# A change to a kernel

A Trainium2 kernel in raw Bass. Each change is traced through the code before it is run; then its result is given, and at the end why.

## The inputs

From the reference program:

~~~python
D_MODEL = 1024
BATCH = 1
SEQ = 512
DEPTH = 2
DEC_BATCH = 8
DEC_SEQ = 16
PAST_LEN = 1024
CHUNK = 64
A_HEADS = 16
A_HEAD_DIM = 64
A_WIDTH = A_HEADS * A_HEAD_DIM
A_DECAY_RANK = 64
A_ICLR_RANK = 64
A_GATE_RANK = 128
A_COLS = 3 * A_WIDTH + A_DECAY_RANK + A_ICLR_RANK + A_GATE_RANK
A_GN_EPS = 64e-5
B_HEADS = 4
B_KEY_DIM = 256
B_VAL_DIM = 512
B_QK_WIDTH = B_HEADS * B_KEY_DIM
B_V_WIDTH = B_HEADS * B_VAL_DIM
B_COLS = 2 * B_QK_WIDTH + 2 * B_V_WIDTH
GATE_COLS = 2 * D_MODEL
IN_COLS = A_COLS + B_COLS + GATE_COLS
FFN_HIDDEN = 4 * D_MODEL
ROPE_BASE = 10000.0
NORM_EPS = 1e-6
kernel_name = 'hybrid_rwkv7_retention_streaming_encoder_step'
_drawn_inputs = setup_inputs
def setup_inputs(seed: int = 0) -> dict:
    key = jax.random.key(seed)
    ks = jax.random.split(key, 32)
    f32 = jnp.float32
    def nrm(i, shape, scale):
        return jax.random.normal(ks[i], shape, f32) * scale
    return {
        'x_prompt': nrm(0, (BATCH, SEQ, D_MODEL), 1.0),
        'x_sample': nrm(1, (DEC_BATCH, DEC_SEQ, D_MODEL), 1.0),
        'state_shift': nrm(2, (DEPTH, DEC_BATCH, A_COLS), 1.0),
        'state_rwkv': nrm(3, (DEPTH, DEC_BATCH, A_HEADS, A_HEAD_DIM, A_HEAD_DIM), 0.3),
        'state_ret': nrm(4, (DEPTH, DEC_BATCH, B_HEADS, B_KEY_DIM, B_VAL_DIM), 0.3),
        'c_prompt': nrm(5, (BATCH, D_MODEL), 1.0),
        'c_sample': nrm(6, (DEC_BATCH, D_MODEL), 1.0),
        'ada_w': nrm(7, (DEPTH, D_MODEL, 6 * D_MODEL), 0.5 * D_MODEL ** -0.5),
        'ada_b': nrm(8, (DEPTH, 6 * D_MODEL), 0.02),
        'norm_pre': 1.0 + nrm(9, (DEPTH, 2, D_MODEL), 0.02),
        'norm_post': 1.0 + nrm(10, (DEPTH, 2, D_MODEL), 0.02),
        'w_in': nrm(11, (DEPTH, D_MODEL, IN_COLS), D_MODEL ** -0.5),
        'a_mu': jax.random.uniform(ks[12], (DEPTH, A_COLS), f32, 0.0, 1.0),
        'a_w0': jax.random.uniform(ks[13], (DEPTH, A_WIDTH), f32, -6.0, -1.0),
        'a_w2': nrm(14, (DEPTH, A_DECAY_RANK, A_WIDTH), 0.1),
        'a_a0': nrm(15, (DEPTH, A_WIDTH), 0.1),
        'a_a2': nrm(16, (DEPTH, A_ICLR_RANK, A_WIDTH), 0.5 * A_ICLR_RANK ** -0.5),
        'a_g2': nrm(17, (DEPTH, A_GATE_RANK, A_WIDTH), A_GATE_RANK ** -0.5),
        'a_kk': 0.85 + nrm(18, (DEPTH, A_WIDTH), 0.05),
        'a_ka': 1.0 + nrm(19, (DEPTH, A_WIDTH), 0.05),
        'a_rk': nrm(20, (DEPTH, A_HEADS, A_HEAD_DIM), 0.1),
        'a_ln_w': 1.0 + nrm(21, (DEPTH, A_WIDTH), 0.02),
        'a_ln_b': nrm(22, (DEPTH, A_WIDTH), 0.02),
        'w_branch_a': nrm(23, (DEPTH, A_WIDTH, D_MODEL), A_WIDTH ** -0.5),
        'w_branch_b': nrm(24, (DEPTH, B_V_WIDTH, D_MODEL), B_V_WIDTH ** -0.5),
        'w_out': nrm(25, (DEPTH, D_MODEL, D_MODEL), D_MODEL ** -0.5),
        'w_ffn_up': nrm(26, (DEPTH, D_MODEL, FFN_HIDDEN), D_MODEL ** -0.5),
        'w_ffn_down': nrm(27, (DEPTH, FFN_HIDDEN, D_MODEL), FFN_HIDDEN ** -0.5),
    }
def setup_inputs(seed=0):
    import zlib
    import numpy as np
    out = dict(_drawn_inputs(seed))
    spreads = {}
    factors = {'norm_post': 4.794, 'a_ln_w': 8.0, 'a_ln_b': 8.0}
    for name, (base, spread) in spreads.items():
        noise = np.random.default_rng([zlib.crc32(name.encode()), seed]).standard_normal(out[name].shape)
        drawn = base * np.exp(spread * noise) if base else spread * noise
        out[name] = __import__('jax').numpy.asarray(drawn.astype(out[name].dtype))
    for name, factor in factors.items():
        out[name] = (out[name] * factor).astype(out[name].dtype)
    return out
~~~

## The kernel

This version passes the check below. Parts that the changes do not touch are left out, as marked.

~~~python
import numpy as np
import concourse.bass as bass
from concourse import mybir
from contextlib import ExitStack
F32 = mybir.dt.float32
F32R = mybir.dt.float32r
ACT = mybir.ActivationFunctionType
ALU = mybir.AluOpType
D = 1024
DEPTH = 2
SEQ, DEC_B, DEC_T, PAST = 512, 8, 16, 1024
TOK = SEQ + DEC_B * DEC_T
HALF = TOK // 2
NBLK = TOK // 128
PB = SEQ // 128
KD = D // 128
A_COLS, B_COLS = 3328, 6144
A_T = A_COLS // 128
# ... lines 19 to 25 left out
NSTREAM = 1 + DEC_B
SCR = 20508
C_ID, C_BD, C_ONE = 0, 128, 256
C_SU, C_SUS, C_IU, C_IUS = 384, 512, 640, 768
C_LC = 896
C_HM = C_LC + 64 * LEVELS
C_EP = C_HM + 2
# ... lines 33 to 39 stand in the diff
K_QD = K_MS + RH * 128
K_KP = K_QD + RH * DEC_T
K_KS = K_KP + RH * PB
NC2 = K_KS + RH * 2
def shape_constants():
# ... lines 45 to 58 left out
        at = C_LC if lv == 0 else C_LC + 64 + 64 * lv
# ... lines 60 to 66 left out
    reset = np.ones(TOK, np.float32)
    reset[0:SEQ:128] = 0
    reset[SEQ::DEC_T] = 0
# ... lines 70 to 75 stand in the diff
    ang = (inv.astype(np.float32)[:, None] * pos[None, :]).astype(np.float32).astype(np.float64)
    k[:, K_COS:K_COS + TOK], k[:, K_SIN:K_SIN + TOK] = np.cos(ang), np.sin(ang)
# ... lines 78 to 93 left out
FILLS = ["fa"] + [f"f{p}" for p in range(PAIRS)] + ["fz"]
OWN_TILES = dict(zip(FILLS, [2] + [7] * (PAIRS - 1) + [10, 3]))
POINTS = {"in": 2, "v": 1, "s": 1, "y": 1, "x": 1, "t": 1, "z": 1, "lt": 0, "la": 2, "lb": 2, "uw": 2, "ca": 1, "cb": 1, "pre": 1, "post": 2, "end": 99}
def filler(l, name):
    g = number_jobs()[0][l, name]
    first = sum(OWN_TILES[n] for n in FILLS[:FILLS.index(name)])
# ... lines 100 to 103 left out
def jobs_of_layer():
    jobs = [("lora", 2, 8, "a"), ("rkv0", 3, 8, "a")]
    jobs += [(n, OWN_TILES[n] + 3 * (n[1].isdigit() and int(n[1]) < PAIRS - 1), 8, "a") for n in FILLS]
    jobs.append(("ba", 8, 8, "v"))
    for h in range(RH):
        jobs.append((f"bb{h}", 8, 4, "v"))
    jobs.append(("out", 8, 8, "v"))
    for f in range(8):
        jobs.append((f"up{f}", 4, 8, "a"))
        jobs.append((f"down{f}", 8, 4, "v"))
    return jobs
# ... lines 115 to 129 left out
STAGES = {
# ... lines 131 to 149 left out
    "ac_rt": [f"a{i}" for i in range(8)] + ["sd0", "sd1", "e0", "sd2", "e1", "sd3", "e2", "e3", "hi0", "hi1", "hi2", "sq4", "sd4", "sp0", "e4",
# ... lines 151 to 156 stand in the diff
    out = []
    for j in range(5):
        out += [f"hx{tag}.{j}"] * (j < 4) + [f"h{tag}.{j - 1}"] * (j > 0)
    return out
def count_marks(head, tail):
    out = []
    for l in range(DEPTH):
        out += [(l, n) for n in head(l)]
        out += [(l, n) for n in tail(l)]
# ... lines 166 to 179 stand in the diff
    PEV, VEV, ACV = marks_pe(), marks_ve(), marks_ac()
    def freed(g, by):
        return FREED_BY[:g].count(by)
    with ExitStack() as ctx:
        def sb(name, cols, dt=F32):
            return ctx.enter_context(nc.sbuf_tensor(name, [128, cols], dt))
        def sem(name):
            return ctx.enter_context(nc.semaphore(name))
# ... lines 188 to 190 left out
        c1 = sb("c1", NC1)
        par = sb("par", 162)
        mod = sb("mod", 48 * NSTREAM)
        mulp = sb("mulp", 4 * 8 * NSTREAM)
        nsh = sb("nsh", A_T * NSTREAM)
# ... lines 196 to 201 stand in the diff
            return buf[:].rearrange("p (t n) -> p t n", n=n)
# ... lines 203 to 206 left out
        ident, bones, ones = c1[:, C_ID:C_ID + 128], c1[:, C_BD:C_BD + 128], c1[:, C_ONE:C_ONE + 128]
        MOD = mod[:].rearrange("p (t s) -> p t s", s=NSTREAM)
        MUL = mulp[:].rearrange("p (w t s) -> p w t s", w=4, s=NSTREAM)
        NSH = nsh[:].rearrange("p (t s) -> p t s", s=NSTREAM)
        PSH = psh[:].rearrange("p (t s) -> p t s", s=DEC_B)
        P_ADA, P_PRE, P_POST, P_MU = 0, 48, 64, 80
        P_W0, P_A0, P_KK, P_KA, P_RK, P_LW, P_LB = (106 + 8 * i for i in range(7))
        def cut(at, cols, n=None):
            v = scr[:, at:at + cols]
# ... lines 216 to 222 stand in the diff
        RS, at3 = cut(at3, TOK)
# ... lines 224 to 230 stand in the diff
        RR, at = cut(at, 2 * TOK, TOK)
        KR2 = [cut(2 * TOK, 2 * d, d)[0] for d in (2 * TOK, 3 * TOK)]
        lam, at = cut(at, TOK)
        cu, at = cut(at, TOK)
        t1, at = cut(at, TOK)
        BO, at = cut(at, 2 * TOK, TOK)
        yb, at = cut(at, TOK)
        sc, at = cut(at, 2 * NBLK * 512)
# ... lines 239 to 245 left out
        XTF, at = cut(at, 2 * NBLK * 128, 128)
        TOKB, at = cut(at, NBLK * 512, 128)
        Z_, at = cut(at, 2 * NBLK * 64, 64)
        WT, at = cut(at, PB * 128, 128)
        U, at = cut(at, NBLK * 128, 128)
        T1 = U.rearrange("p t (q n) -> p (t q) n", n=64)
        SS, at = cut(at, 64)
        SSF, at = cut(at, 64)
        SPO, at = cut(at, 128)
        SU, at = cut(at, 128)
        PCS, at = cut(at, 2 * DEC_B, DEC_B)
        FP, at = cut(at, 2 * PB, PB)
        EM, at = cut(at, 2 * PB, PB)
        MID, at = cut(at, PB)
        KR, at = cut(at, 2 * NBLK, 2)
        GR, at = cut(at, 2 * NBLK, 2)
        assert at <= SCR - 2 * TOK, at
        ZT, _ = cut(SCR - 2 * TOK, 2 * TOK, TOK)
        RAW = acc[:, 0:3 * TOK].rearrange("p (t n) -> p t n", n=TOK)
        SN = acc[:, 3 * TOK:3 * TOK + 512].rearrange("p (b n) -> p b n", n=128)
        QK, at = cut(0, 4 * TOK, TOK)
        VY, at = cut(at, 4 * TOK, TOK)
        SG, at = cut(at, 4 * TOK, TOK)
        VT, at = cut(at, NBLK * RV, RV)
        KP, at = cut(at, PB * RK, RK)
        PT, at = cut(at, 1280 + 128)
        YT, at = cut(at, 3 * RV, RV)
        SR, at = cut(at, 3 * 1024, 1024)
        C2, at = cut(at, 2 * TOK + 652 + DEC_T)
# ... lines 275 to 279 left out
        RQ = lw[:, 1920:1920 + NBLK + 1]
# ... lines 281 to 287 stand in the diff
        pe_mark, ve_mark, ac_mark = sem("pe_mark"), sem("ve_mark"), sem("ac_mark")
        stage_sem = {n: sem(n) for n in STAGES}
        gate_first = [sem("gate_first0"), sem("gate_first1")]
        ya_hi, ya_lo, gate_in = sem("ya_hi"), sem("ya_lo"), [sem("gate_in0"), sem("gate_in1")]
        ve_order, ac_order = sem("ve_order"), sem("ac_order")
        w_in = [sem("w_in0"), sem("w_in1")]
        hi_done, lo_done, mm_done = sem("hi_done"), sem("lo_done"), sem("mm_done")
        psum_read_a, psum_read_v = sem("psum_read_a"), sem("psum_read_v")
        tmp_used, relu_done, sq_done, up_sq = sem("tmp_used"), sem("relu_done"), sem("sq_done"), sem("up_sq")
        const_in, par_in, ada_in, x_in, ret_in, rw_in, lw_in, m_in, x_back = (
            sem("const_in"), sem("par_in"), [sem("ada_in0"), sem("ada_in1")], sem("x_in"), sem("ret_in"), sem("rw_in"),
            sem("lw_in"), sem("m_in"), sem("x_back"))
# ... lines 300 to 305 stand in the diff
            sem("x_out"), sem("m_out"), sem("rw_out"), sem("sh_out"), sem("y_out"), sem("kp_out"))
        zero_done = sem("zero_done")
# ... lines 308 to 319 left out
        up_v = io["w_ffn_up"].rearrange("l (k p) (c n) -> l c p k n", p=128, n=128)
        down_v = io["w_ffn_down"].rearrange("l (f k p) (c n) -> l f c p k n", p=128, k=4, n=128)
# ... lines 322 to 328 stand in the diff
            if name == "rkv0":
# ... lines 330 to 334 left out
            if name in FILLS:
                _, kind, i = filler(l, name)[i]
# ... lines 337 to 349 left out
        def job_tiles(eng, l, name, tile, peel=0):
            g0 = START[l, name]
            n = dict((j[0], j[1]) for j in jobs_of_layer())[name]
            if n < 8 or name in FILLS or name == "ba":
                for i in range(n):
                    tile(g0 + i, i, (g0 + i) % 2)
                return
            for i in range(peel):
                tile(g0 + i, i, (g0 + i) % 2)
            with eng.Fori(peel // 2, n // 2) as turn:
                for s in range(2):
                    tile(turn * 2 + (g0 + s), turn * 2 + s, (g0 + s) % 2)
# ... lines 362 to 364 left out
        def part_of(l, name, emit, each=1):
            tiles_, units = units_in(name)
            at_ = [0]
            def point(where):
                count = POINTS[where if where in POINTS else where.rstrip("0123456789")] * each
# ... lines 370 to 378 left out
        def wait_mark(eng, which, *key):
            s_, v_ = {"pe": (pe_mark, PEV), "ve": (ve_mark, VEV), "ac": (ac_mark, ACV)}[which]
            eng.wait_ge(s_, v_[key])
# ... lines 382 to 384 left out
        def _(sp):
            def load_tile(l, name):
                kt = dict((j[0], j[2]) for j in jobs_of_layer())[name]
                def tile(g, i, s):
                    if isinstance(g, int) and g - 4 in spilled:
                        f, place = spilled[g - 4]
                        sp.wait_ge(psum_read_a, freed(g - 3, "a"))
                        sp.dma_start(scratch["z"][place], ZT[:, f % 2]).then_inc(z_out[f % 2], 16)
                    if not isinstance(g, int) or g >= 2:
                        sp.wait_ge(lo_done, g - 1)
                    if name == "ba" and i >= 2:
                        sp.wait_ge(psum_read_v, freed(g - 1, "v"))
                        sp.dma_start(ZT[:, i % 2], scratch["z"][GATE0 + i]).then_inc(gate_in[i % 2], 16)
                    sp.dma_start(WR[:, s, 0:kt], weight_of(l, name, i)).then_inc(w_in[s], 16)
                job_tiles(sp, l, name, tile, 4 if name[0] == "b" else 2)
# ... lines 400 to 405 left out
            sp.dma_start(c1[:], io["const1"]).then_inc(const_in, 16)
# ... lines 407 to 433 stand in the diff
                    src = io[nm][l]
                    src = src.rearrange("a b -> (a b)") if len(src.shape) == 2 else src
                    n = src.shape[0] // 128
                    po.dma_start(PR[r0:r0 + n, col:col + 128], src.rearrange("(t n) -> t n", n=128)).then_inc(par_in, 16)
                po.dma_start(lw[0:64, 0:D], io["a_w2"][l]).then_inc(lw_in, 16)
                po.dma_start(lw[64:128, 0:D], io["a_a2"][l]).then_inc(lw_in, 16)
                po.dma_start(lw[:, D:2 * D], io["a_g2"][l]).then_inc(lw_in, 16)
                if l:
                    wait_mark(po, "ve", l - 1, "x2")
                    wait_mark(po, "pe", l - 1, "ffn")
                po.dma_start(SHR[0:DEC_B, :], io["state_shift"][l]).then_inc(shr_in, 16)
                if l == 0:
                    wait_mark(po, "ac", 0, "x4")
# ... lines 447 to 520 left out
                for t in range(KD):
                    po.wait_ge(psum_read_v, freed(START[l, f"bb{RH - 1}"] + t, "v"))
                    po.dma_start(MS[:, t], scratch["m"][:, t]).then_inc(m_in, 16)
# ... lines 524 to 538 stand in the diff
            def mark(ins, *key):
                mark_n[0] += 1
                assert PEV[key] == mark_n[0], (key, mark_n)
                ins.then_inc(pe_mark, 1)
            def mm(out, lhsT, rhs, start=True, stop=True):
                return pe.matmul(out, lhsT, rhs, start=start, stop=stop, skip_group_check=True)
            def tr(out, in_):
                n = in_.shape[0]
                return pe.transpose(out, in_, c1[0:n, C_ID:C_ID + n])
# ... lines 548 to 550 left out
                    pe.wait_ge(psum_read_v, freed(g, "v"))
# ... lines 552 to 558 stand in the diff
                def operand(k, part):
# ... lines 560 to 581 left out
                def tile(g, i, s):
                    if parts and isinstance(i, int) and i < 2:
                        return
                    pe.wait_ge(lo_done, g + 1)
                    if not isinstance(i, int) or i >= 2:
                        pe.wait_ge(psum_read_a if by == "a" else psum_read_v, i + (freed(g0, by) - 1))
                    elif behind:
                        psum_clear(g - 1)
                    for k in range(kt):
                        if name[:2] == "do" and isinstance(i, int) and i == 0:
# ... lines 592 to 598 stand in the diff
                        last = mm(ps[:, bank + hf, 0:HALF], mat, src[:, i, HALF * hf:HALF * hf + HALF], i == 0, i == n - 1)
# ... lines 600 to 614 left out
            def units_of(l, name, each=1):
                g0, units = START[l, name], units_in(name)[1]
# ... lines 617 to 975 left out
            def norm_sums(l, name, wait, src):
                for j in range(4):
                    wait_mark(pe, "ac", l, f"{wait}.{j}")
                    for i in (2 * j, 2 * j + 1):
                        for hf in range(2):
                            last = mm(ps[:, hf, 0:HALF], ones, src[:, i, HALF * hf:HALF * hf + HALF], i == 0, i == KD - 1)
# ... lines 982 to 998 stand in the diff
                    for b in range(NBLK):
                        if b == 4:
                            wait_mark(pe, "ac", l, "x0")
                        for k in range(KD):
                            last = tr(ps[:, 2 * (b % 4) + k // 4, 128 * (k % 4):128 * (k % 4) + 128], XR[:, b, 128 * k:128 * k + 128])
# ... lines 1004 to 1032 stand in the diff
                pe.wait_ge(lw_in, 48 * (l + 1))
                point = units_of(l, "fa")
# ... lines 1035 to 1042 left out
                point("end")
                wait_stage(pe, "ac_ch", PAIRS * l + PAIRS - 1, "sout")
# ... lines 1045 to 1062 stand in the diff
            for b in range(NBLK):
                if b == 4:
                    wait_mark(pe, "ac", DEPTH - 1, "o0")
# ... lines 1066 to 1069 left out
        def _(ac):
            mark_n, order_n = [0], [0]
            def do(out, in_, f=ACT.Copy, **kw):
                order_n[0] += 1
                ac.activation(out, in_, f, **kw).then_inc(ac_order, 1)
                ac.wait_ge(ac_order, order_n[0])
            def mark(*key):
                mark_n[0] += 1
                assert ACV[key] == mark_n[0], (key, mark_n)
                ac.sem_inc(ac_mark, 1)
            def split(g, s, kt):
                ac.wait_ge(w_in[s], (g - s) * 8 + 16)
# ... lines 1082 to 1088 stand in the diff
                    par_ = i % 2 if isinstance(i, int) else (s - g0) % 2
                    if FREED_BY[g0] == "a":
# ... lines 1091 to 1096 left out
                        else:
                            if i + t0 >= 2:
                                ac.wait_ge(tmp_used, i + t0 - 1)
# ... lines 1100 to 1112 stand in the diff
                        split(g + 2, s, KT[g + 2])
# ... lines 1114 to 1116 left out
            def job_tiles_ve(eng, l, name, tile):
                g0 = START[l, name]
# ... lines 1119 to 1156 left out
            def evictions_of(l, name):
                tiles_ = filler(l, name)
                def beside(i, q):
                    if q == 3:
                        g, kind, o = tiles_[i]
                        if kind == "rkv":
                            ac.wait_ge(mm_done, g + 1)
                            ac.activation(halves(RAW[:, o]), two_banks(0), ACT.Copy).then_inc(psum_read_a, 1)
                        else:
                            f = l * SPILLED + o
                            if f >= 2:
                                ac.wait_ge(z_out[f % 2], 16 * (f // 2))
                            ac.wait_ge(mm_done, g + 1)
                            fn = ACT.Sigmoid if o >= Z_ALL else ACT.Silu if o % 12 >= 8 else ACT.Copy
                            ac.activation(halves(ZT[:, f % 2]), two_banks(0), fn).then_inc(psum_read_a, 1)
                        split_next(g, g % 2)
# ... lines 1173 to 1175 left out
                def beside(i, q):
                    if q == units - 1:
                        split_next(g0 + i, (g0 + i) % 2)
# ... lines 1179 to 1317 left out
            def retention(l, h):
# ... lines 1319 to 1416 left out
                point("end")
# ... lines 1418 to 1450 stand in the diff
                gemm(l, "lora")
                wait_mark(ac, "ve", l, "lora")
# ... lines 1453 to 1468 left out
                for t in range(4, 8):
                    wait_stage(ac, "ve_gn", PAIRS * l + t, "ya")
                    do(H[0][:, t], ACC[:, t])
                    ac.sem_inc(ya_hi, 1)
                for h in range(RH):
                    retention(l, h)
                gemm(l, f"bb{RH - 1}")
                for j in range(4):
# ... lines 1477 to 1498 stand in the diff
                mark(DEPTH - 1, f"o{b}")
        @block.vector
        def _(ve):
# ... lines 1502 to 1508 left out
            stt = lambda o, a, s, b, o0, o1: after(ve.scalar_tensor_tensor(o, a, s, b, o0, o1))
            MUL_, ADD, SUB = ALU.mult, ALU.add, ALU.subtract
            def mark(*key):
                mark_n[0] += 1
                assert VEV[key] == mark_n[0], (key, mark_n)
                ve.sem_inc(ve_mark, 1)
# ... lines 1515 to 1524 left out
            def gemm(l, name, beside=None):
                g0 = START[l, name]
# ... lines 1527 to 1546 left out
                def both(g, i, s):
                    tile(g, i, s)
                    split_next(g, s)
                    if beside:
                        beside(i)
# ... lines 1552 to 1563 left out
            def variance(l, tag, pe_name):
                wait_mark(ve, "pe", l, pe_name)
# ... lines 1566 to 1569 left out
            def by_stream(a):
# ... lines 1571 to 1578 stand in the diff
                        tt(S1[:, two], X[:, two], RS[:, None, :].to_broadcast([128, 2, TOK]), MUL_)
                        tt(by_stream(S1[:, two]), by_stream(S1[:, two]), of_stream(MUL[:, 2 * w, two]), MUL_)
                        tt(by_stream(S1[:, two]), by_stream(S1[:, two]), of_stream(MOD[:, 24 * w + 2 * j:24 * w + 2 * j + 2]), ADD)
                        mark(l, f"hx{tag}.{j}")
                    if j:
                        wait_mark(ve, "ac", l, f"hi{tag}.{j - 1}")
                        two = slice(2 * j - 2, 2 * j)
                        tt(H[1][:, two], S1[:, two], H[0][:, two].bitcast(F32), SUB)
                        mark(l, f"h{tag}.{j - 1}")
# ... lines 1588 to 1611 left out
            def low_parts_of(l, name):
                tiles_ = filler(l, name)
                def beside(i, q):
                    if q == 1 and to_split:
                        g = to_split.pop()
                        split_next(g, g % 2)
                    if q == 3:
                        to_split.append(tiles_[i][0])
# ... lines 1620 to 1847 left out
            def retention(l, h):
# ... lines 1849 to 1941 left out
                point("end")
            split(0, 0, 8)
# ... lines 1944 to 1958 stand in the diff
                token_shift(ZL[:, 1], 25, t1)
                mark(l, "lora")
# ... lines 1961 to 1985 left out
                ve.wait_ge(m_in, 32 * KD * (l + 1))
# ... lines 1987 to 1991 left out
                for j in range(4):
# ... lines 1993 to 1995 left out
                    mark(l, f"mg{j}")
                    if j:
# ... lines 1998 to 2009 stand in the diff
        'w_branch_a', 'w_branch_b', 'w_out', 'w_ffn_up', 'w_ffn_down']
_OUTS = [(1, SEQ, D), (DEC_B, DEC_T, D), (DEPTH, 1, A_COLS), (DEPTH, 1, 16, 64, 64), (DEPTH, 1, RH, RK, RV),
         (DEPTH, DEC_B, A_COLS), (DEPTH, DEC_B, 16, 64, 64), (DEPTH, DEC_B, RH, RK, RV)]
def program(nc, shapes):
    io = {n: nc.dram_tensor(f"in_{n}_dram", s, F32, kind="ExternalInput").ap() for n, s in shapes.items()}
    outs = [nc.dram_tensor(f"out_{i}_dram", s, F32, kind="ExternalOutput").ap() for i, s in enumerate(_OUTS)]
# ... lines 2016 to 2027 left out
~~~

## The check

Each version is built for the chip and then run in the instruction-level simulator with its race detector on. The run must end, and the outputs must be finite and agree with the reference within bounds. A version can fail by a data race, a semaphore race, a deadlock, NaN or inf, wrong values, a read of memory that it has not written, or a refusal by the build. The simulator fills memory that was never written with NaN and refuses most reads of bytes that still belong to an earlier tile.

## Change 1, to the kernel above

~~~diff
--- before.py
+++ after.py
@@ -33,7 +33,8 @@
 C_RM = C_EP + 2
 C_PM = C_RM + TOK
 C_EPS = C_PM + 128
-NC1 = C_EPS + 1
+C_SEL = C_EPS + 1
+NC1 = C_SEL + NSTREAM
 K_COS, K_SIN = 0, TOK
 K_MW = 2 * TOK
 K_MS = K_MW + RH * SEQ
@@ -70,6 +71,7 @@
     c[:, C_RM:C_RM + TOK] = reset
     c[:, C_PM:C_PM + 128] = i[:, None] % 64 == i[None, :] % 64
     c[:, C_EPS] = EPS
+    c[:, C_SEL:C_SEL + NSTREAM] = i[:, None] % 32 == np.arange(NSTREAM)[None, :]
     k = np.zeros((128, NC2), np.float32)
     inv = np.float32(10000.0) ** (-np.linspace(0.0, 1.0, RK // 2, dtype=np.float32))
     pos = np.concatenate([np.arange(SEQ), PAST + np.tile(np.arange(DEC_T), DEC_B)]).astype(np.float32)
@@ -151,6 +153,14 @@
                                             "hi3", "sp1", "hi4"],
     "ve_ro": ["rope"],
 }
+ADA_N = 256
+ADA_LAYER = 6 * D // ADA_N
+ADA_FIRST = 2 * D // ADA_N
+ADA_OUT = (0, 0, 2, 2, 2, 2, 2, 2)
+ADA_SUMS, ADA_POST, ADA_PRE = 1, 5, 1
+ADA_FFN = (0, 3, 3, 3, 3, 3, 3, 3)
+ADA_AHEAD = ADA_FIRST + sum(ADA_OUT)
+assert ADA_AHEAD + ADA_SUMS + ADA_POST + ADA_PRE + sum(ADA_FFN) == 2 * ADA_LAYER
 def four(name):
     return [f"{name}.{j}" for j in range(4)]
 def pre_marks(tag):
@@ -166,14 +176,14 @@
     assert len(set(out)) == len(out)
     return {k: n + 1 for n, k in enumerate(out)}
 def marks_pe():
-    return count_marks(lambda l: ["par", "ct"] + [f"x{b}" for b in range(NBLK)] * (l == 0) + ["shr", "n0"],
+    return count_marks(lambda l: ["par"] + (["ct"] + [f"x{b}" for b in range(NBLK)]) * (l == 0) + ["shr", "n0"],
                        lambda l: ["nsh", "mix", "n1", "ffn"] + [f"o{b}" for b in range(NBLK)] * (l == DEPTH - 1))
 def marks_ve():
-    return count_marks(lambda l: ["mod", "var0"] + pre_marks("0") + ["lora"],
+    return count_marks(lambda l: ["var0"] + pre_marks("0") + ["lora"],
                        lambda l: ["mg0", "mg1", "ms0", "mg2", "ms1", "mg3", "ms2", "ms3", "varm"] + four("xm") + ["x1", "var1"] + pre_marks("1") + ["varf"] + four("xf") + ["x2"])
 def marks_ac():
-    return count_marks(lambda l: ["silu", "par", "ct"] + [f"x{b}" for b in range(NBLK)] * (l == 0) + ["mod"] + four("sq0") + ["sd0"] + four("hi0") + ["lora"],
-                       lambda l: ["mh0", "mh1", "mh2", "mh3", "nsh"] + four("sqm") + ["sdm"] + four("sq1") + ["sd1"] + four("hi1") + four("sqf") + ["sdf"] + [f"o{b}" for b in range(NBLK)] * (l == DEPTH - 1))
+    return count_marks(lambda l: ["silu"] * (l == 0) + ["par"] + (["ct"] + [f"x{b}" for b in range(NBLK)]) * (l == 0) + four("sq0") + ["sd0", "mod"] + four("hi0") + ["lora"],
+                       lambda l: ["mh0", "mh1", "mh2", "mh3", "nsh"] + ["mod1"] * (l == 0) + four("sqm") + ["sdm"] + four("sq1") + ["sd1"] + four("hi1") + ["mod2"] * (l == 0) + four("sqf") + ["sdf"] + [f"o{b}" for b in range(NBLK)] * (l == DEPTH - 1))
 def build(nc, io, outs, scratch):
     START, FREED_BY, KT = number_jobs()
     TILES = len(FREED_BY)
@@ -196,6 +206,7 @@
         psh = sb("psh", A_T * DEC_B)
         lw = sb("lw", 2 * D)
         acc = sb("acc", KD * TOK)
+        ct = sb("ct", 8 * 32)
         scr = sb("scr", SCR)
         ps = ctx.enter_context(nc.psum_tensor("ps", [128, 8, 512], F32))
         def tiles(buf, n=TOK):
@@ -216,7 +227,6 @@
             return (v.rearrange("p (t n) -> p t n", n=n) if n else v), at + cols
         X, at = cut(0, KD * TOK, TOK)
         S1, at = cut(at, KD * TOK, TOK)
-        AW, _ = cut(at, 2 * 4096)
         XR, at2 = cut(at, NBLK * D, D)
         TM, at3 = cut(at, 2 * TOK, TOK)
         FT, at3 = cut(at3, 2 * TOK, TOK)
@@ -224,7 +234,21 @@
         at4 = 2 * KD * TOK + 8192
         PR, at4 = cut(at4, 256)
         CR, at4 = cut(at4, D)
-        CT, at4 = cut(at4, 8 * NSTREAM, NSTREAM)
+        CT = ct[:].rearrange("p (k n) -> p k n", n=32)
+        AWS, at4 = cut(2 * KD * TOK + 3200, 2 * KD * ADA_N, KD * ADA_N)
+        NSR, at4 = cut(at4, 7 * 128)
+        TM0, _ = cut(2 * KD * TOK, KD * ADA_N)
+        assert at4 <= 2 * KD * TOK + 8192
+        ROW, _ = cut(SCR - 2 * ADA_N, 2 * ADA_N, ADA_N)
+        def first_tile(n):
+            at_ = KD * ADA_N * (n % 5)
+            if n % 5 < 2:
+                return acc[:, at_:at_ + KD * ADA_N]
+            return (AWS[:, 1], AWS[:, 0], TM0)[n % 5 - 2]
+        def turned_bank(m):
+            return 7 if ADA_AHEAD <= m < ADA_LAYER else 6
+        def ada_tile(m):
+            return (first_tile(m) if m < ADA_FIRST else AWS[:, m % 2]).rearrange("p (k n) -> p k n", n=ADA_N)
         ZL, at = cut(0, 2 * TOK, TOK)
         kk, at = cut(at, TOK)
         ic, at = cut(at, TOK)
@@ -281,7 +305,6 @@
         HEAD_CONSTS = ((0, K_MW, SEQ), (512, K_MS, 128), (640, K_QD, DEC_T), (656, K_KP, PB), (660, K_KS, 2))
         H_MW, H_MS, H_QD, H_KP, H_KS = (C2[:, 2 * TOK + a:2 * TOK + a + n] for a, _, n in HEAD_CONSTS)
         cosT, sinT = C2[:, 0:TOK], C2[:, TOK:2 * TOK]
-        NSR, _ = cut(2 * KD * TOK + 3200, A_COLS)
         SHR, _ = cut(KD * TOK, A_COLS)
         MS, _ = cut(2 * KD * TOK, KD * TOK, TOK)
         G1, _ = cut(KD * TOK, KD * TOK, TOK)
@@ -300,6 +323,7 @@
         sr_in = [sem(f"sr_in{i}") for i in range(3)]
         sr_out = [sem(f"sr_out{i}") for i in range(3)]
         shr_in = sem("shr_in")
+        ada_first, ct_zero = [sem(f"ada_first{n}") for n in range(ADA_FIRST)], sem("ct_zero")
         ada_used, ada_row, ada_turned = sem("ada_used"), sem("ada_row"), sem("ada_turned")
         z_out, qk_in, vg_in, sg_in = [sem("z_out0"), sem("z_out1")], sem("qk_in"), sem("vg_in"), sem("sg_in")
         x_out, m_out, rw_out, sh_out, y_out, kp_out = (
@@ -322,7 +346,7 @@
         ba_v = io["w_branch_a"].rearrange("l (k p) (c n) -> l c p k n", p=128, n=128)
         bb_v = io["w_branch_b"].rearrange("l (f k p) (c n) -> l f c p k n", p=128, k=4, n=128)
         out_v = io["w_out"].rearrange("l (k p) (c n) -> l c p k n", p=128, n=128)
-        ada_v = io["ada_w"].rearrange("l (k p) (c n) -> l c p k n", p=128, n=512)
+        ada_v = io["ada_w"].rearrange("l (k p) (c n) -> l c p k n", p=128, n=ADA_N)
         def weight_of(l, name, i):
             if name == "lora":
                 return w_in_v[l, 24 + i]
@@ -407,27 +431,30 @@
             sp.dma_start(XR[:, 0:PB], io["x_prompt"][0].rearrange("(b p) n -> p b n", p=128)).then_inc(x_in, 16)
             sp.dma_start(XR[:, PB], io["x_sample"].rearrange("b t n -> (b t) n")).then_inc(x_in, 16)
             for l in range(DEPTH):
-                load_tile(l, "lora")
-                if l:
-                    wait_mark(sp, "ve", l - 1, "x2")
-                    sp.wait_ge(sh_out, 32 * l)
-                else:
-                    wait_mark(sp, "pe", l, "x4")
-                for n in range(12):
-                    m = 12 * l + n
-                    if m >= 2:
-                        sp.wait_ge(ada_used, m - 1)
-                    sp.dma_start(AW[:, 4096 * (n % 2):4096 * (n % 2) + 4096].rearrange("p (k n) -> p k n", k=8), ada_v[l, n]
-                                 ).then_inc(ada_in[n % 2], 16)
-                for name, *_ in jobs_of_layer()[1:]:
+                if l == 0:
+                    load_tile(l, "lora")
+                    for n in range(ADA_FIRST):
+                        if n == 3:
+                            wait_mark(sp, "pe", 0, "x4")
+                        if n >= 5:
+                            sp.wait_ge(ada_used, n - 4)
+                        sp.dma_start(ada_tile(n), ada_v[0, n]).then_inc(ada_first[n], 16)
+                for name, *_ in jobs_of_layer()[l == 0:]:
                     load_tile(l, name)
         @block.gpsimd
         def _(po):
+            def ada_load(m):
+                if m >= ADA_FIRST + 2:
+                    po.wait_ge(ada_used, m - 1)
+                l_, n = divmod(m, ADA_LAYER)
+                po.dma_start(ada_tile(m), ada_v[l_, n]).then_inc(ada_in[m % 2], 16)
+            po.memset(ct[:], 0.0).then_inc(ct_zero, 1)
             for l in range(DEPTH):
                 if l:
                     wait_mark(po, "ve", l - 1, "mg3")
-                po.dma_start(CR[0:1, :], io["c_prompt"]).then_inc(par_in, 16)
-                po.dma_start(CR[1:NSTREAM, :], io["c_sample"]).then_inc(par_in, 16)
+                else:
+                    po.dma_start(CR[0:1, :], io["c_prompt"]).then_inc(par_in, 16)
+                    po.dma_start(CR[1:NSTREAM, :], io["c_sample"]).then_inc(par_in, 16)
                 rows = [(0, "ada_b", 0), (48, "norm_pre", 0), (64, "norm_post", 0), (80, "a_mu", 0)]
                 rows += [(8 * j, nm, 128) for j, nm in enumerate(["a_w0", "a_a0", "a_kk", "a_ka", "a_rk", "a_ln_w", "a_ln_b"])]
                 for r0, nm, col in rows:
@@ -524,15 +551,23 @@
                     po.dma_start(G1[:, t], scratch["z"][Z_ALL + t]).then_inc(m_in, 16)
                 wait_mark(po, "ve", l, "mg3")
                 po.dma_start(X, scratch["x"]).then_inc(x_back, 16)
+                if l == 0:
+                    for m in range(ADA_FIRST, ADA_AHEAD + 2):
+                        ada_load(m)
                 wait_mark(po, "ac", l, "nsh")
-                po.dma_start(outs[2][l], NSR[0:1, :]).then_inc(sh_out, 16)
-                po.dma_start(outs[5][l], NSR[1:NSTREAM, :]).then_inc(sh_out, 16)
+                for g in range(4):
+                    n = min(7, A_T - 7 * g) * 128
+                    po.dma_start(outs[2][l][:, 896 * g:896 * g + n], NSR[32 * g:32 * g + 1, 0:n]).then_inc(sh_out, 16)
+                    po.dma_start(outs[5][l][:, 896 * g:896 * g + n], NSR[32 * g + 1:32 * g + NSTREAM, 0:n]).then_inc(sh_out, 16)
+                if l == 0:
+                    for m in range(ADA_AHEAD + 2, 2 * ADA_LAYER):
+                        ada_load(m)
             for b in range(NBLK):
                 wait_mark(po, "ac", DEPTH - 1, f"o{b}")
                 dst = outs[0][0, 128 * b:128 * b + 128] if b < PB else outs[1].rearrange("b t n -> (b t) n")
                 po.dma_start(dst, XR[:, b]).then_inc(y_out, 16)
             po.wait_ge(y_out, 16 * NBLK)
-            po.wait_ge(sh_out, 32 * DEPTH)
+            po.wait_ge(sh_out, 128 * DEPTH)
         @block.tensor
         def _(pe):
             mark_n = [0]
@@ -552,7 +587,32 @@
             def operand_of(name, k, part):
                 in_r = k < 4 if name == "ba" else int(name[2:]) % 2 if name[:2] == "bb" else name[:2] == "do"
                 return (R if in_r else H)[part][:, k]
-            def gemm(l, name, parts=()):
+            ada_n, to_turn = [0], []
+            def ada_turn():
+                m = to_turn.pop()
+                pe.wait_ge(ada_row, m + 1)
+                for j in range(2):
+                    t = 2 * (m % ADA_LAYER) + j
+                    last = mm(ps[:, turned_bank(m), NSTREAM * t:NSTREAM * t + NSTREAM], ROW[:, m % 2, 128 * j:128 * j + 128], c1[:, C_SEL:C_SEL + NSTREAM])
+                last.then_inc(ada_turned, 1)
+            def ada(count):
+                for m in range(ada_n[0], ada_n[0] + count):
+                    if m < ADA_FIRST:
+                        pe.wait_ge(ada_first[m], 16)
+                    else:
+                        pe.wait_ge(ada_in[m % 2], 16 * ((m - ADA_FIRST) // 2 + 1))
+                    if m >= 2:
+                        pe.wait_ge(ada_row, m - 1)
+                    w = ada_tile(m)
+                    for k in range(KD):
+                        g = 32 * (k % 4)
+                        last = mm(ps[g:g + 32, 4 + m % 2, 0:ADA_N], CT[:, k], w[:, k], k < 4, k >= 4)
+                    last.then_inc(ada_used, 1)
+                    if to_turn:
+                        ada_turn()
+                    to_turn.append(m)
+                ada_n[0] += count
+            def gemm(l, name, parts=(), beside=None):
                 g0 = START[l, name]
                 kt = dict((j[0], j[2]) for j in jobs_of_layer())[name]
                 by = FREED_BY[g0]
@@ -592,7 +652,12 @@
                             pe.wait_ge(tmp_used, 32 * l + 4 * int(name[-1]) + k + 1)
                         last = step(s, k)
                     last.then_inc(mm_done, 1)
-                job_tiles(pe, l, name, tile, 2)
+                if beside:
+                    for i in range(8):
+                        tile(g0 + i, i, (g0 + i) % 2)
+                        beside(i)
+                else:
+                    job_tiles(pe, l, name, tile, 2)
             def channel_sums(mat, src, n, bank):
                 for hf in range(2):
                     for i in range(n):
@@ -982,17 +1047,17 @@
                 mark(last, l, name)
             pe.wait_ge(const_in, 16)
             for l in range(DEPTH):
-                pe.wait_ge(par_in, 13 * 16 * (l + 1))
+                pe.wait_ge(par_in, 16 * (13 + 11 * l))
                 if l:
                     wait_mark(pe, "ve", l - 1, "varf")
                 tr(ps[:, 0, 0:106], PR[0:106, 0:128])
                 last = tr(ps[:, 0, 106:162], PR[0:56, 128:256])
                 mark(last, l, "par")
-                wait_mark(pe, "ac", l, "silu")
-                for k in range(KD):
-                    last = tr(ps[:, 2, NSTREAM * k:NSTREAM * k + NSTREAM], CR[0:NSTREAM, 128 * k:128 * k + 128])
-                mark(last, l, "ct")
                 if l == 0:
+                    wait_mark(pe, "ac", l, "silu")
+                    for k in range(KD):
+                        last = tr(ps[:, 2, NSTREAM * k:NSTREAM * k + NSTREAM], CR[0:NSTREAM, 128 * k:128 * k + 128])
+                    mark(last, l, "ct")
                     pe.wait_ge(x_in, 32)
                     wait_mark(pe, "ac", l, "par")
                     wait_mark(pe, "ac", l, "ct")
@@ -1004,29 +1069,14 @@
                         mark(last, l, f"x{b}")
                     wait_mark(pe, "ac", l, "x4")
                 wait_mark(pe, "ac", l, "par")
-                wait_mark(pe, "ac", l, "ct")
-                for n in range(13):
-                    m = 12 * l + n
-                    if n < 12:
-                        pe.wait_ge(ada_in[n % 2], 16 * (6 * l + n // 2 + 1))
-                        if n >= 2:
-                            pe.wait_ge(ada_row, m - 1)
-                        a = AW[:, 4096 * (n % 2):4096 * (n % 2) + 4096].rearrange("p (k n) -> p k n", k=8)
-                        for k in range(KD):
-                            last = mm(ps[0:NSTREAM, 5 + n % 2, :], CT[:, k], a[:, k], k == 0, k == KD - 1)
-                        last.then_inc(ada_used, 1)
-                    if n:
-                        pe.wait_ge(ada_row, m)
-                        for j in range(4):
-                            t = 4 * (n - 1) + j
-                            last = tr(ps[:, 7, NSTREAM * t:NSTREAM * t + NSTREAM], CR[0:NSTREAM, 512 * ((n - 1) % 2) + 128 * j:512 * ((n - 1) % 2) + 128 * j + 128])
-                        last.then_inc(ada_turned, 1)
                 pe.wait_ge(shr_in, 16 * (l + 1))
                 for t in range(A_T):
                     last = tr(ps[:, 2, 8 * t:8 * t + 8], SHR[0:DEC_B, 128 * t:128 * t + 128])
                 mark(last, l, "shr")
-                wait_mark(pe, "ac", l, "mod")
                 norm_sums(l, "n0", "sq0", S1)
+                if l == 0:
+                    ada(ADA_FIRST)
+                    ada_turn()
                 gemm(l, "lora", [(l, f"h0.{j}") for j in range(4)])
                 gemm(l, "rkv0")
                 wait_mark(pe, "ac", l, "lora")
@@ -1045,18 +1095,30 @@
                 for h in range(RH):
                     retention(l, h)
                 gemm(l, f"bb{RH - 1}", [(RH * l + RH - 1, "lo4")] * 2)
-                gemm(l, "out", [(l, f"ms{j}") for j in range(4)])
+                gemm(l, "out", [(l, f"ms{j}") for j in range(4)], (lambda i: ada(ADA_OUT[i])) if l == 0 else None)
                 psum_clear(START[l, "up0"])
                 for t in range(A_T):
-                    last = tr(ps[0:NSTREAM, t // 4, 128 * (t % 4):128 * (t % 4) + 128], NSH[:, t])
+                    g, j = 32 * (t // 7), t % 7
+                    last = mm(ps[g:g + NSTREAM, 2 + j // 4, 128 * (j % 4):128 * (j % 4) + 128], NSH[:, t], ident)
                 mark(last, l, "nsh")
-                wait_mark(pe, "ac", l, "nsh")
+                if l == 0:
+                    ada_turn()
+                    ada(ADA_SUMS)
                 norm_sums(l, "mix", "sqm", ACC)
+                if l == 0:
+                    ada(ADA_POST)
                 wait_mark(pe, "ve", l, "varm")
                 norm_sums(l, "n1", "sq1", S1)
+                if l == 0:
+                    ada(ADA_PRE)
+                wait_mark(pe, "ac", l, "nsh")
                 for f in range(8):
+                    if l == 0:
+                        ada(ADA_FFN[f])
                     gemm(l, f"up{f}", [(l, f"h1.{j}") for j in range(4)] if f == 0 else ())
                     gemm(l, f"down{f}")
+                if l == 0:
+                    ada_turn()
                 psum_clear(START[l, "down7"] + 8)
                 norm_sums(l, "ffn", "sqf", ACC)
             wait_mark(pe, "ve", DEPTH - 1, "x2")
@@ -1082,7 +1144,21 @@
                 if not isinstance(g, int) or g >= 2:
                     ac.wait_ge(mm_done, g - 1)
                 ac.activation(WH[:, s, 0:kt], WR[:, s, 0:kt], ACT.Copy).then_inc(hi_done, 1)
-            def gemm(l, name):
+            ada_n = [0]
+            def ada_rows(count):
+                for m in range(ada_n[0], ada_n[0] + count):
+                    ac.wait_ge(ada_used, m + 1)
+                    if m >= 2:
+                        ac.wait_ge(ada_turned, m - 1)
+                    do(ROW[:, m % 2], ps[:, 4 + m % 2, 0:ADA_N])
+                    ac.sem_inc(ada_row, 1)
+                ada_n[0] += count
+            def modulation(first, end):
+                ac.wait_ge(ada_turned, end)
+                t0, t1_ = (2 * (m % ADA_LAYER) for m in (first, end - 1))
+                cols = slice(NSTREAM * t0, NSTREAM * (t1_ + 2))
+                do(mod[:, cols], ps[:, turned_bank(first), cols])
+            def gemm(l, name, beside=None):
                 g0, n, kt = START[l, name], *next((j[1], j[2]) for j in jobs_of_layer() if j[0] == name)
                 t0 = 32 * l + (4 * int(name[2:]) if name[:2] == "up" else 0)
                 def tile(g, i, s):
@@ -1100,13 +1176,18 @@
                             ac.activation(halves(TM[:, par_]), src, ACT.Relu).then_inc(psum_read_a, 1)
                             ac.wait_ge(psum_read_a, freed(g, "a") + 1)
                             ac.activation(R[0][:, i], TM[:, par_], ACT.Square).then_inc(up_sq, 1)
-                job_tail(l, name, tile)
-            def job_tail(l, name, tile):
+                job_tail(l, name, tile, beside)
+            def job_tail(l, name, tile, beside):
                 g0 = START[l, name]
                 def both(g, i, s):
                     tile(g, i, s)
                     split_next(g, s)
-                job_tiles_ve(ac, l, name, both)
+                if beside:
+                    for i in range(8):
+                        both(g0 + i, i, (g0 + i) % 2)
+                        beside(i)
+                else:
+                    job_tiles_ve(ac, l, name, both)
             def split_next(g, s):
                 if isinstance(g, int):
                     if g + 2 < TILES:
@@ -1418,33 +1499,29 @@
             split(0, 0, 8)
             split(1, 1, 8)
             for l in range(DEPTH):
-                ac.wait_ge(par_in, 13 * 16 * (l + 1))
-                do(CR[0:NSTREAM, :], CR[0:NSTREAM, :], ACT.Silu)
-                mark(l, "silu")
+                ac.wait_ge(par_in, 16 * (13 + 11 * l))
+                if l == 0:
+                    do(CR[0:NSTREAM, :], CR[0:NSTREAM, :], ACT.Silu)
+                    mark(l, "silu")
                 wait_mark(ac, "pe", l, "par")
                 do(par[:], ps[:, 0, 0:162])
                 mark(l, "par")
-                wait_mark(ac, "pe", l, "ct")
-                do(CT, ps[:, 2, 0:72].rearrange("p (k s) -> p k s", s=NSTREAM))
-                mark(l, "ct")
                 if l == 0:
+                    wait_mark(ac, "pe", l, "ct")
+                    ac.wait_ge(ct_zero, 1)
+                    do(CT[:, :, 0:NSTREAM], ps[:, 2, 0:72].rearrange("p (k s) -> p k s", s=NSTREAM))
+                    mark(l, "ct")
                     for b in range(NBLK):
                         wait_mark(ac, "pe", l, f"x{b}")
                         do(X[:, :, 128 * b:128 * b + 128], ps[:, 2 * (b % 4):2 * (b % 4) + 2, :].rearrange("p a (t n) -> p (a t) n", n=128))
                         mark(l, f"x{b}")
-                for n in range(12):
-                    m = 12 * l + n
-                    ac.wait_ge(ada_used, m + 1)
-                    if n >= 2:
-                        ac.wait_ge(ada_turned, m - 1)
-                    do(CR[0:NSTREAM, 512 * (n % 2):512 * (n % 2) + 512], ps[0:NSTREAM, 5 + n % 2, :])
-                    ac.sem_inc(ada_row, 1)
-                ac.wait_ge(ada_turned, 12 * (l + 1))
-                do(mod[:], ps[:, 7, 0:432])
-                mark(l, "mod")
                 wait_mark(ac, "pe", l, "shr")
                 do(psh[:], ps[:, 2, 0:208])
                 norm(l, X, S1, "0")
+                if l == 0:
+                    ada_rows(ADA_FIRST)
+                modulation(ADA_LAYER * l, ADA_LAYER * 2 if l else ADA_FIRST)
+                mark(l, "mod")
                 high_part(l, "0", START[l, "lora"])
                 ac.wait_ge(x_out, 16 * (l + 1))
                 wait_mark(ac, "ve", l, "h0.3")
@@ -1477,22 +1554,35 @@
                     wait_mark(ac, "ve", l, f"mg{j}")
                     do(H[0][:, 2 * j:2 * j + 2], ACC[:, 2 * j:2 * j + 2])
                     mark(l, f"mh{j}")
-                gemm(l, "out")
+                gemm(l, "out", (lambda i: ada_rows(ADA_OUT[i])) if l == 0 else None)
                 wait_mark(ac, "pe", l, "nsh")
-                do(NSR[0:NSTREAM, :], ps[0:NSTREAM].rearrange("p a n -> p (a n)")[:, 0:A_COLS])
+                if l:
+                    ac.wait_ge(sh_out, 128 * l)
+                do(NSR[0:105, :], ps[0:105, 2:4].rearrange("p a n -> p (a n)")[:, 0:896])
                 mark(l, "nsh")
+                if l == 0:
+                    modulation(ADA_FIRST, ADA_AHEAD)
+                    mark(l, "mod1")
                 ac.wait_ge(psum_read_v, freed(START[l, "up0"], "v"))
                 norm(l, S1, ACC, "m")
+                if l == 0:
+                    ada_rows(ADA_SUMS + ADA_POST)
                 norm(l, X, S1, "1", lambda j: wait_mark(ac, "ve", l, f"xm.{j}"))
                 high_part(l, "1", START[l, "up0"])
+                if l == 0:
+                    modulation(ADA_AHEAD, ADA_LAYER)
+                    mark(l, "mod2")
+                    ada_rows(ADA_PRE)
                 wait_mark(ac, "ve", l, "h1.3")
                 for f in range(8):
+                    if l == 0:
+                        ada_rows(ADA_FFN[f])
                     gemm(l, f"up{f}")
                     gemm(l, f"down{f}")
                 ac.wait_ge(psum_read_v, freed(START[l, "down7"] + 8, "v"))
                 norm(l, S1, ACC, "f")
             wait_mark(ac, "ve", DEPTH - 1, "x2")
-            ac.wait_ge(sh_out, 32 * DEPTH)
+            ac.wait_ge(sh_out, 128 * DEPTH)
             for b in range(NBLK):
                 wait_mark(ac, "pe", DEPTH - 1, f"o{b}")
                 do(XR[:, b], ps[:, 2 * (b % 4):2 * (b % 4) + 2, :].rearrange("p a n -> p (a n)"))
@@ -1571,8 +1661,21 @@
                 return a[:, :, SEQ:TOK].rearrange("p k (b t) -> p k b t", t=DEC_T)
             def of_stream(w):
                 return w[:, :, 1:NSTREAM, None].to_broadcast([128, 2, DEC_B, DEC_T])
-            def pre_norm(l, tag, w, pe_name):
+            ALL_SCALES = tuple((2 * w + post, 24 * w + 8 + 8 * post, (P_POST if post else P_PRE) + 8 * w, post) for w in range(2) for post in range(2))
+            def modulated(l, name, tiles_, scales):
+                wait_mark(ve, "ac", l, name)
+                a, b = tiles_
+                tt(MOD[:, a:b], MOD[:, a:b], par[:, P_ADA + a:P_ADA + b, None].to_broadcast([128, b - a, NSTREAM]), ADD)
+                for which, t, g, post in scales:
+                    gain = par[:, g:g + 8, None].to_broadcast([128, KD, NSTREAM])
+                    if post:
+                        tt(MUL[:, which], MOD[:, t:t + 8], gain, MUL_)
+                    else:
+                        stt(MUL[:, which], MOD[:, t:t + 8], 1.0, gain, ADD, MUL_)
+            def pre_norm(l, tag, w, pe_name, before=None):
                 variance(l, tag, pe_name)
+                if before:
+                    before()
                 for j in range(5):
                     if j < 4:
                         two = slice(2 * j, 2 * j + 2)
@@ -1944,15 +2047,8 @@
             split(1, 1, 8)
             ve.wait_ge(const_in, 16)
             for l in range(DEPTH):
-                wait_mark(ve, "ac", l, "mod")
-                tt(MOD, MOD, par[:, P_ADA:P_ADA + 48, None].to_broadcast([128, 48, NSTREAM]), ADD)
-                for w in range(2):
-                    npre = par[:, P_PRE + 8 * w:P_PRE + 8 * w + 8, None].to_broadcast([128, KD, NSTREAM])
-                    npost = par[:, P_POST + 8 * w:P_POST + 8 * w + 8, None].to_broadcast([128, KD, NSTREAM])
-                    stt(MUL[:, 2 * w], MOD[:, 24 * w + 8:24 * w + 16], 1.0, npre, ADD, MUL_)
-                    tt(MUL[:, 2 * w + 1], MOD[:, 24 * w + 16:24 * w + 24], npost, MUL_)
-                mark(l, "mod")
-                pre_norm(l, "0", 0, "n0")
+                scales = (((0, 16), ALL_SCALES[0:1]) if l == 0 else ((0, 48), ALL_SCALES))
+                pre_norm(l, "0", 0, "n0", lambda: modulated(l, "mod", *scales))
                 gemm(l, "lora")
                 ve.wait_ge(psum_read_a, freed(START[l, "rkv0"], "a"))
                 token_shift(ZL[:, 0], 24, t1)
@@ -1998,12 +2094,16 @@
                         low_part(j - 1)
                 low_part(3)
                 gemm(l, "out")
+                if l == 0:
+                    modulated(l, "mod1", (16, 40), ALL_SCALES[1:3])
                 ve.wait_ge(x_back, 16 * (l + 1))
                 post_norm(l, "m", 0, "mix", "x1")
                 pre_norm(l, "1", 1, "n1")
                 for f in range(8):
                     gemm(l, f"up{f}")
                     gemm(l, f"down{f}")
+                if l == 0:
+                    modulated(l, "mod2", (40, 48), ALL_SCALES[3:])
                 post_norm(l, "f", 1, "ffn", "x2")
 _INS = ['x_prompt', 'x_sample', 'state_shift', 'state_rwkv', 'state_ret', 'c_prompt', 'c_sample', 'ada_w', 'ada_b', 'norm_pre',
         'norm_post', 'w_in', 'a_mu', 'a_w0', 'a_w2', 'a_a0', 'a_a2', 'a_g2', 'a_kk', 'a_ka', 'a_rk', 'a_ln_w', 'a_ln_b',
~~~

### Trace

1. The hunks, in the diff's order.
- Constants: `C_SEL`, 9 columns, is added to c1.
- Schedule: ADA_N=256, 24 tiles a layer, 8 first, AHEAD=20.
- Marks: VE loses "mod"; ACT moves it and adds "mod1" and "mod2".
- Buffers: new `ct`; `AW` and the wide `NSR` go; AWS, a narrow NSR, TM0 and ROW come.
- Semaphores: ada_first[8] and ct_zero.
- SP: eight first loads remain, and the layer-1 `sp.wait_ge(sh_out, 32 * l)` goes.
- GpSimd: `ada_load`, and eight shift-output DMAs a layer.
- PE: `ada` in banks 4/5, turned tiles in banks 6/7, nsh in banks 2/3.
- ACT: `ada_rows` and `modulation`. VE: `modulated` in three parts.

2. Is the schedule consistent? 20+1+5+1+21 = 48 = 2*24. In each tile, k=0..3 start quadrants 0, 32, 64, 96 and k=4..7 accumulate there. The Trainium skill's PSUM page makes zero regions bank × quadrant, so the starts do not disturb each other. The `C_SEL` product sums rows s, 32+s, 64+s and 96+s into stream s. CT columns 9..31 come from the memset, and ACT waits `ct_zero`. The values are right.

3. Do the handshakes end? PE runs m=0..7, then turns 7, so turned=8 and `modulation(0, 8)` passes. In "out", m=8..19 run and 18 is turned; after nsh `ada_turn()` makes 20, and `modulation(8, 20)` passes. `ada(1)` runs m=20. `ada(5)` runs m=21..25 and turns 20..24; ACT rows 20..25 follow norm "m", whose sums PE issued earlier. `modulation(20, 24)` needs 24 and finds 25. m=26 is PRE, f=1..7 give m=27..47, and the last turn makes 48, which layer 1 awaits. No cycle is visible.

4. Do the banks collide? PE tile m waits `ada_row >= m-1`, so the row copy of m-2 from that bank is over. Bank 6 is read for tiles 8..19 before ACT makes row 24, which PE needs for its first layer-1 write there. Tiles 20..23 use bank 7. Layer 1 starts with banks 0, 2 and 0/1 only, leaving bank 6 intact. The gemm banks are in left-out lines.

5. Loads. `ada_first[n]` is one semaphore per tile. n=0,1 go to acc, n=2 to AWS[1] at columns 15488..17536, above XR, which ends at 15360. n=3 awaits PE "x4" before it enters XR. n=5,6,7 await used 1, 2, 3. On GpSimd, m=8 follows "mg3", when MS (10240..15360) has been read; m=10 waits used 9, m=21 waits 20, m=22 waits 21. Parities alternate, with 16 per earlier tile. These close.

6. Does TM0 (10240..12288) meet the norm's temporaries? TM and FT cover 10240..12800, and RS is 12800..13440. TM0 is live through norm "0". The shown lines use RS there; the body of `variance` is left out and shows no conflict.

7. Marks. ACT emits sq0, sd0, mod, hi0, later nsh, mod1, sqm, sdm, sq1, sd1, hi1, mod2, sqf, matching `marks_ac`. VE scales [1:3] use tiles 16..23 and 32..39 inside 16..40; the last uses 40..47. Layer-1 `par` is overwritten only after "varf", and VE's mod2 read precedes varf.

8. nsh. t=0..25 go to quadrant t//7, with j=0..6 filling 896 columns of banks 2/3. The last quadrant has five tiles, and its DMA takes 640 columns. The copy of partitions 0:105 also reads stale rows, but the x transposes wrote all columns of these banks. PE waits "nsh" before up0. Eight DMAs of 16 give 128, matching the new totals.

9. Which lines free the NSR bytes? NSR spans 13440+4096 = 17536 to 18432. In layer 0 GpSimd issues `po.dma_start(outs[2][l]...NSR...)`, which reads it. Formerly layer 1 was gated: SP waited `sh_out` before the ada loads, PE waited for those loads, and later work followed. That wait is gone and layer 1 has no ada loads. The remaining shown waits are `ac.wait_ge(sh_out, 128 * l)` just before the layer-1 NSR copy, ACT's final wait and GpSimd's final wait.

10. Is the range rewritten before that wait? Retention cuts add up as QK 2560, VY 5120, SG 7680, VT 10240, KP 11264, PT 12672, YT 14208, SR 17280, C2 to 19228. C2 covers NSR wholly, its cos/sin part being 17280..18560. Layer 1 fills and uses C2 in retention, well before its nsh copy. The rwkv cuts WT and U together also run up to 18432, unless left-out lines shift them. So the layer-0 DMA read and the layer-1 write of C2 overlap in bytes.

11. Does another edge close it? Later GpSimd DMAs, such as `ada_load`, do have completions PE awaits. The Trainium skill's DMA page says completion is not FIFO per issuing engine, and that the order an author has is the completion semaphore. It also says that within one queue of one SDMA engine a later completion implies the earlier read is done, which may cover 128-partition loads behind these small reads. That is an inference about hardware queues, not a wait on `sh_out`. A left-out `sh_out` wait could close it, but none is printed. Time makes an actual wrong byte unlikely; a detector working by semaphores would still report the pair.

12. ROW (19996..20508) aliases ZT. Layer-0 first rows precede the fills, and out rows follow the last ba gate. Layer-1 ZT writes on ACT follow turned 48. CR ends at 19712. This closes.

13. Ranking: schedule, values and bank reuse trace clean. The open place is the layer-0 NSR output DMA against layer-1 scratch writes in 17536..18432, whose gate went with SP's removed wait. The forecast is a data race, with real uncertainty over whether queue order is credited.

Verdict before the run: it fails with a data race (chance of passing: 44 in 100).

### Result

The version passed the check. It also gave the right result on a Trainium2 chip.

## Why change 1 passed

A near version failed with a data race:

~~~text
PsumBankConflict: PSUM bank conflict (core 0): Activation READ(ps) and the earlier PE WRITE(ps) both use PSUM bank 6, partitions 0-31, and nothing orders them: the earlier instruction is PE instruction #11014 and engine Activation is only synchronized with PE instructions through #11004.
Prior Instruction I-14611 :  PE Matmult out=[dt.float32@ps_set+3099:[[4096, 128], [1, 9]]] in=[dt.float32@c1_set+2117:[[2126, 128], [1, 9]], dt.float32@scr_set+20380:[[20508, 128], [1, 128]]] start_tensor_calc=True stop_tensor_calc=True tile_size=(128, 128) tile_position=(0, 0)  update:S[ada_turned]++1
[cut]
~~~

From that version to this one:

~~~diff
--- before.py
+++ after.py
@@ -246,4 +246,6 @@
                 return acc[:, at_:at_ + KD * ADA_N]
             return (AWS[:, 1], AWS[:, 0], TM0)[n % 5 - 2]
+        def turned_bank(m):
+            return 7 if ADA_AHEAD <= m < ADA_LAYER else 6
         def ada_tile(m):
             return (first_tile(m) if m < ADA_FIRST else AWS[:, m % 2]).rearrange("p (k n) -> p k n", n=ADA_N)
@@ -590,9 +592,7 @@
                 m = to_turn.pop()
                 pe.wait_ge(ada_row, m + 1)
-                if m == 32:
-                    wait_mark(pe, "ac", 0, "mod2")
                 for j in range(2):
                     t = 2 * (m % ADA_LAYER) + j
-                    last = mm(ps[:, 6, NSTREAM * t:NSTREAM * t + NSTREAM], ROW[:, m % 2, 128 * j:128 * j + 128], c1[:, C_SEL:C_SEL + NSTREAM])
+                    last = mm(ps[:, turned_bank(m), NSTREAM * t:NSTREAM * t + NSTREAM], ROW[:, m % 2, 128 * j:128 * j + 128], c1[:, C_SEL:C_SEL + NSTREAM])
                 last.then_inc(ada_turned, 1)
             def ada(count):
@@ -1158,5 +1158,5 @@
                 t0, t1_ = (2 * (m % ADA_LAYER) for m in (first, end - 1))
                 cols = slice(NSTREAM * t0, NSTREAM * (t1_ + 2))
-                do(mod[:, cols], ps[:, 6, cols])
+                do(mod[:, cols], ps[:, turned_bank(first), cols])
             def gemm(l, name, beside=None):
                 g0, n, kt = START[l, name], *next((j[1], j[2]) for j in jobs_of_layer() if j[0] == name)
~~~

`modulation(ADA_AHEAD, ADA_LAYER)` waits for `ada_turned` 24. PE's `ada(ADA_PRE)` then runs tile 26 and turns tile 25. That turn waits for `ada_row` 26, which ACT has already given through `ada_rows(ADA_SUMS + ADA_POST)`. So nothing orders the turn of 25 with the copy of tiles 20..23.

The near version put both in bank 6. Its message fits: 3099 - 3072 = 27 = 9*3, so t=3, which is m=25, j=1. PE #11004 to #11014 is ten instructions: eight products of tile 26 and two turning products. #11004 is thus likely the last "n1" sum, which ACT awaits in `norm`. The old wait at `m == 32` came too late.

`return 7 if ADA_AHEAD <= m < ADA_LAYER else 6` puts the tiles being copied in bank 7 and the turn of 25 in bank 6. Bank 6's earlier reader, `modulation(ADA_FIRST, ADA_AHEAD)`, precedes row 24 on ACT, and the turn of 24 needs `ada_row` 25. The turn of 26 needs row 26, made after `mod2`. The deciding rule is in the message and the PSUM page: two engines may not use one bank and quadrant unordered, even at disjoint columns.

The trace in hindsight. Steps 9 and 10 describe the removed wait and the overlap in bytes correctly. Step 11 went wrong in saying that a detector working by semaphores would still report the pair, and step 13 in forecasting a data race from it. Step 11 wrote that queue order "is an inference about hardware queues, not a wait on `sh_out`" and did not credit it. The printed GpSimd code issues the loads `for m in range(ADA_AHEAD + 2, 2 * ADA_LAYER)` after the NSR stores. PE waits for their `ada_in`. The Trainium skill's DMA page guarantees that earlier descriptors of the same queue and engine have finished reading when a later one completes. This is the likely closing edge; the pass does not single it out. So the passing version has the overlap in bytes but no reported race.

Step 3 says that `modulation(20, 24)` "finds 25". The count may already be 26, since the turn of 25 needs only `ada_row` 26. Step 4 noted the separate banks correctly, but never ran this overlap, the place where the change could most easily break.

To carry over. When one engine copies finished columns of a PSUM bank while PE runs ahead, find every PE write, up to the furthest, that the semaphores already given allow and that nothing orders with the copy, and check that its bank or quadrant differs. Before calling a removed store wait a race, check for a later, awaited DMA on the same queue that shows the earlier reads finished.
